# A change to a kernel

A Trainium2 kernel in Tile. Each change is traced through the code before it is run; then its result is given, and at the end why.

## The inputs

From the reference program:

~~~python
D_MODEL = 1024
BATCH = 1
SEQ = 1024
DEPTH = 2
DEC_BATCH = 8
DEC_SEQ = 4
PAST_LEN = 1024
PAGE_SIZE = 128
HEAD_DIM = 64
SB_HEADS = 8
SB_WIDTH = SB_HEADS * HEAD_DIM
SB_BIAS_INIT = -6.0
LRU_WIDTH = D_MODEL // 2
LRU_BLOCKS = 8
LRU_BLOCK_W = LRU_WIDTH // LRU_BLOCKS
CONV_W = 4
RGLRU_C = 8.0
DIL_HEADS = D_MODEL // HEAD_DIM
DIL_WIDTH = DIL_HEADS * HEAD_DIM
DIL_PAIRS = ((128, 1), (512, 4), (2048, 16))
DIL_MAX_WINDOW = 2048
D_FF = 4 * D_MODEL
REL_BUCKETS = 32
REL_MAX_DIST = 2048
Q_BLOCK = 128
NORM_EPS = 1e-6
N_EVEN = (DEPTH + 1) // 2
N_ODD = DEPTH // 2
AB_IN_WIDTH = 3 * SB_WIDTH + 2 * LRU_WIDTH
kernel_name = 'hybrid_sb_rglru_dilated_decode_step'
~~~

The reference program's inputs, by name, type and shape:

~~~text
x_prompt: float32 [1, 1024, 1024]
x_sample: float32 [8, 4, 1024]
cache_sb_k: float32 [1, 80, 128, 8, 64]
cache_sb_v: float32 [1, 80, 128, 8, 64]
state_conv: float32 [1, 8, 3, 512]
state_lru: float32 [1, 8, 512]
cache_dil_k: float32 [1, 8, 1024, 16, 64]
cache_dil_v: float32 [1, 8, 1024, 16, 64]
page_table: int32 [8, 8]
rel_bias: float32 [32, 16]
norm_mix: float32 [2, 1024]
norm_ffn: float32 [2, 1024]
norm_final: float32 [1024]
w_in_ab: float32 [1, 1024, 2560]
sb_bias: float32 [1, 8]
conv_w: float32 [1, 4, 512]
conv_b: float32 [1, 512]
lru_wa: float32 [1, 8, 64, 64]
lru_ba: float32 [1, 512]
lru_wx: float32 [1, 8, 64, 64]
lru_bx: float32 [1, 512]
lru_lambda: float32 [1, 512]
w_out_ab: float32 [1, 1024, 1024]
w_in_c: float32 [1, 1024, 3072]
w_out_c: float32 [1, 1024, 1024]
w_ff1: float32 [2, 1024, 4096]
w_ff2: float32 [2, 4096, 1024]
~~~

## The kernel

This version passes the check below. Parts that the changes do not touch are left out, as marked.

~~~python
from contextlib import ExitStack
from functools import partial
from bisect import bisect
from heapq import heappop, heappush
import numpy as np
import concourse.bass as bass
import concourse.tile as tile
from concourse import mybir
F = mybir.dt.float32
R = mybir.dt.float32r
I32 = mybir.dt.int32
AF = mybir.ActivationFunctionType
# ... lines 13 to 16 left out
SEQ = 1024
NS = 32
NT = SEQ + NS
# ... lines 20 to 27 left out
NV = 1160
PKW = 160
SQ2PI2 = 1.5957691216057308
def f32(ap):
    return ap.bitcast(F)
# ... lines 33 to 122 left out
class Pool:
# ... lines 124 to 130 left out
    def tile(self, shape, dtype, **kw):
        t = self.p.tile(shape, dtype, **kw)
        return self.clock.tile(t, (self.name, kw["tag"]), kw["bufs"]) if "tag" in kw else t
class Trunk:
# ... lines 135 to 162 left out
    def mm(self, out, w, x, start, stop):
        self.nc.tensor.matmul(out, w, x, start=start, stop=stop)
        n = int(np.prod(x.shape[1:]))
        m = int(np.prod(w.shape[1:]))
        self.passed(max(n, 2 * m) if x.dtype == R else max(4 * n, 4 * m), [out], [w, x])
# ... lines 168 to 181 left out
    def take(self, dtype=F, shape=(128, 512), n=1):
        return self.place("u", lambda: self.upool.tile(list(shape), dtype, name=self.nm("u"), tag="u", bufs=self.nu), n)
    def take_raw(self):
        return self.place("raw", lambda: self.upool.tile([128, 4, 128], F, name=self.nm("raw"), tag="raw", bufs=self.nraw))
    def take_pair(self):
        return self.place("U", lambda: self.upool.tile([128, 1024], R, name=self.nm("U"), tag="U", bufs=self.npair))
    def take_ps(self, shape, n=1):
# ... lines 189 to 246 left out
        return self.psum.tile(shape, F, name=self.nm(tag), tag=tag, bufs=bufs)
    def mm_ps(self, shape):
        return self.ps(shape, "mm", 2)
    def tr_ps(self, shape):
        return self.ps(shape, "tr", 4)
    def load_w(self, src, kb, cols):
        s, h, l = (self.wp.tile([128, kb, cols], d, name=self.nm("w"), tag="w", bufs=5) for d in (F, R, R))
        self.nc.sync.dma_start(s, src)
        return s, h, l
    def split_w(self, s, h, l):
        kb = h.shape[1]
        for c in (slice(0, kb // 2), slice(kb // 2, kb)):
            self.nc.scalar.activation(h[:, c], s[:, c], AF.Copy)
        self.nc.gpsimd.tensor_sub(l, s, f32(h))
    def weights(self, src, kb, cols, wait=0):
# ... lines 262 to 264 left out
    def mm3(self, ps, terms):
        n = len(terms)
        for i, (wh, wl, xh, xl) in enumerate(terms):
            mm = self.mm
            mm(ps, wh, xh, start=i == 0, stop=False)
            mm(ps, wh, xl, start=False, stop=False)
            mm(ps, wl, xh, start=False, stop=i == n - 1)
            if i < n - 1:
                yield 0, 0
    def new_x(self):
        xh = [self.xp.tile([128, NT], R, name=self.nm("xh"), tag="xh", bufs=8) for _ in range(8)]
        xl = [self.xp.tile([128, NT], R, name=self.nm("xl"), tag="xl", bufs=8) for _ in range(8)]
# ... lines 277 to 291 left out
    def norm_done(self, h, g, st):
        def done(m, s):
            if m == 7:
                self.norm_block(m, h[m], g, st, s)
            elif s.stop == NT:
                self.norm_block(m, h[m], g, st, slice(0, NT))
        return done
    def norm_finish(self, st):
        acc = st["acc"]
        rstd = st["rstd"] = self.rp.tile([128, NT], F, name=self.nm("rstd"), tag="rstd", bufs=1)
        def sums():
            ps = self.tr_ps([128, 9])
            for t in range(9):
                n = 128 if t < 8 else NS
                self.mm(ps[:n, t:t + 1], acc[:, t * 128:t * 128 + n], self.ones[:, 0:1],
# ... lines 307 to 311 left out
    def spread_rstd(self, r, rstd):
        nc = self.nc
        for c in range(3):
            pb = self.tr_ps([128, 384])
            w = 0
            for t in range(3 * c, 3 * c + 3):
                n = 128 if t < 8 else NS
                self.mm(pb[:, w:w + n], r[:n, t:t + 1].to_broadcast([n, 128]),
# ... lines 320 to 322 left out
    def rsqrt(self, ps, last=True):
# ... lines 324 to 385 left out
    def load_x(self, hs):
# ... lines 387 to 402 left out
        for j, nme in enumerate(("conv_b", "lru_ba", "lru_bx", "lru_lambda")):
# ... lines 404 to 434 left out
        for half in range(2):
            for k in range(8):
# ... lines 437 to 439 left out
                block(k, slice(half * 512, half * 512 + 512), p.rearrange("p a b -> p (a b)"), k)
            if half == 0:
# ... lines 442 to 444 left out
                for k in range(8):
                    block(k, slice(SEQ, NT), p[:, k, :], k)
# ... lines 447 to 457 left out
    def project(self, st, w, evac):
        wh, wl = w
        for c in range(3):
            s = slice(c * CW, (c + 1) * CW)
# ... lines 462 to 466 left out
            yield 0, self.slot("mm", 2)
# ... lines 468 to 470 left out
    def lru_phase(self, st, rstd):
        nc = self.nc
        V = self.vec
        with self.pool("lru") as lp:
            def T(tag, bufs=2, dtype=F, shape=(128, NT)):
                return lp.tile(list(shape), dtype, name=self.nm(tag), tag=tag, bufs=bufs)
# ... lines 477 to 527 left out
    def lru_conv(self, f, xr, oc, T):
# ... lines 529 to 531 left out
        xrs = xr[:, SEQ:].rearrange("p (b t) -> p b t", t=4)
# ... lines 533 to 537 left out
        xcs = xc[:, SEQ:].rearrange("p (b t) -> p b t", t=4)
        for j in (2, 1, 0):
            d = 3 - j
            nc.vector.scalar_tensor_tensor(xc[:, d:SEQ], xr[:, :SEQ - d], cw[j], xc[:, d:SEQ],
                                           op0=OP.mult, op1=OP.add)
            nc.vector.scalar_tensor_tensor(xcs, xp[:, :, j:j + 4], cw[j], xcs, op0=OP.mult, op1=OP.add)
        nc.gpsimd.tensor_copy(oc[:, f, 0:3], xr[:, SEQ - 3:SEQ])
        nc.gpsimd.tensor_copy(oc[:, f, 3:27].rearrange("p (b j) -> p b j", j=3), xrs[:, :, 1:4])
        return xc
    def lru_block(self, f, g, xc, bd, sp4, tiny, oc, T):
# ... lines 548 to 554 left out
        for dst, m, bc in ((u, bd[f], 37), (ig, bd[4 + f], 38)):
            for c in range(3):
                s = slice(c * CW, (c + 1) * CW)
                ps = self.tr_ps([128, CW])
                self.mm(ps, m, xc[:, s], start=True, stop=True)
                nc.scalar.activation(dst[:, s], ps, AF.Sigmoid, bias=V[:, bc:bc + 1])
        nc.scalar.activation(ge, ge, AF.Sigmoid, scale=SQ2PI2)
        nc.gpsimd.tensor_mul(ge, ge, g)
        a, z = T("a"), T("z")
        nc.scalar.activation(a, u, AF.Exp, scale=sp4[:, 1, f:f + 1])
        nc.scalar.activation(u, u, AF.Tanh, scale=sp4[:, 0, f:f + 1])
        nc.scalar.activation(z, u, AF.Abs_reciprocal_sqrt, bias=tiny)
        w, e = T("w"), T("e")
        nc.vector.tensor_scalar_add(w, u, 1.0)
        nc.vector.scalar_tensor_tensor(e, a, 1.0, w, op0=OP.add, op1=OP.mult)
        nc.vector.tensor_scalar(e, e, 0.25, -1.0, op0=OP.mult, op1=OP.add)
        nc.vector.scalar_tensor_tensor(e, a, 1.0, e, op0=OP.add, op1=OP.mult)
        nc.vector.tensor_mul(a, u, e)
        nc.scalar.activation(a, a, AF.Identity, scale=2.0, bias=1.0)
        y = w
        nc.vector.tensor_mul(y, u, z)
        nc.vector.tensor_mul(z, y, z)
        nc.vector.scalar_tensor_tensor(y, z, -3.0, y, op0=OP.add, op1=OP.mult)
        nc.vector.tensor_mul(y, y, e)
        nc.gpsimd.tensor_mul(ig, ig, xc)
        nc.vector.tensor_mul(y, y, ig)
        a0 = a[:, SEQ:].rearrange("p (b t) -> p b t", t=4)[:, :, 0]
        y0 = y[:, SEQ:].rearrange("p (b t) -> p b t", t=4)[:, :, 0]
        ah = T("ah", shape=(128, 8))
        nc.vector.tensor_mul(ah, a0, V[:, 24:32])
        nc.vector.tensor_add(y0, y0, ah)
        nc.vector.memset(a0, 0.0)
        h = T("hsc", 1)
        nc.vector.tensor_tensor_scan(h, a, y, 0.0, OP.mult, OP.add)
        nc.gpsimd.tensor_copy(oc[:, f, 27:28], h[:, SEQ - 1:SEQ])
        nc.gpsimd.tensor_copy(oc[:, f, 28:36], h[:, SEQ:].rearrange("p (b t) -> p b t", t=4)[:, :, 3])
        nc.vector.tensor_mul(ge, ge, h)
        nc.sync.dma_start(self.mix[0][4 + f], ge)
    def projections(self, st, rstd, win, width, pairs, T):
        nc = self.nc
        units = [(pp, nme, j * width + p * 128) for p, pp in enumerate(pairs)
                 for j, nme in enumerate(("q32", "k32", "v32"))]
        def load(u):
            w = self.load_w(win[:, :, units[u][2]:units[u][2] + 128], 8, 128)
            return w, self.after(14000, self.split_w, *w, need=w[:1], made=w[1:])
        nxt = st["w"] if "w" in st else load(0)
        for u, (pp, nme, _) in enumerate(units):
            (_, *w), ready = nxt
            yield 0, [ready]
            ready.run()
            if u + 1 < len(units):
                nxt = load(u + 1)
            def ev(ps, s):
                if s.start == 0:
                    pp[nme] = T(nme)
                if nme == "q32":
                    nc.vector.scalar_tensor_tensor(pp[nme][:, s], ps, 1.0 / 8, rstd[:, s], op0=OP.mult, op1=OP.mult)
                else:
                    nc.vector.tensor_mul(pp[nme][:, s], ps, rstd[:, s])
            yield from self.project(st, w, ev)
            if nme == "v32":
                yield None
    def split_pair(self, pp, T, far):
# ... lines 618 to 624 stand in the diff
        def rows(t, natural=False):
            if not far:
                return t
            if natural:
# ... lines 629 to 634 stand in the diff
        def split_k(c, x, kh):
            nc.scalar.activation(cut(kh, x, c), cut(k, x, c), AF.Copy)
            (nc.gpsimd if far and c else nc.vector).tensor_sub(cut(kh, 64 - x, c), cut(k, x, c), f32(cut(kh, x, c)))
        a, b = (0, qa), (64, qb)
        c, d = (0, ka), (64, kb)
        t = 0
        pp["split"] = []
        for f, o, e in ((split_q, 0, a), (split_k, 0, c), (split_q, 0, b), (split_k, 0, d),
# ... lines 643 to 649 stand in the diff
            nc.vector.tensor_sub(l, src[:, N], f32(h))
        pp["split_s"] = [self.after(0, split_s, pp[n + "sh"], pp[n + "sl"], src) for n, src in (("q", q), ("k", k))]
    def kv_out(self, pp, T, p, nme, dst, dss, far=False):
        nc = self.nc
        cs = slice(p * 128, (p + 1) * 128)
        if nme == "v32":
            pp["vlo"] = []
            v2 = pp["v2"] = T("v2", dtype=R, shape=(128, 8, 2, 2, HD))
        src = pp[nme]
        for hf in range(2):
            yield 0, [TR, U]
            ps = self.take_ps([128, 4, 128])
            for j in range(4):
                t = hf * 4 + j
                self.tr(ps[:, j, :], src[:, t * 128:(t + 1) * 128], self.ident)
            o = self.take(shape=(128, 4, 128), n=1 + (nme == "v32"))
            nc.scalar.activation(o, ps, AF.Copy)
            self.after(300, nc.sync.dma_start, dst[:, hf * 4:hf * 4 + 4, cs], o, drops=[o])
            if nme == "v32":
                ov = o.rearrange("p a (h d) -> p a h d", h=2)
                vh = v2[:, hf * 4:hf * 4 + 4, :, 0, :]
                nc.scalar.activation(vh, ps.rearrange("p a (h d) -> p a h d", h=2), AF.Copy)
                pp["vlo"].append(self.after(300, nc.gpsimd.tensor_sub, v2[:, hf * 4:hf * 4 + 4, :, 1, :], ov, f32(vh), drops=[o]))
            self.drop(ps)
        if far and nme == "v32":
            yield 0, [TR]
            ps = self.take_ps([128, 4, 128])
            rows = src[:, :512].rearrange("p (j r) -> p r j", r=4)
            for r in range(4):
                self.tr(ps[:, r, :], rows[:, r], self.ident)
            vf = pp["vf"] = T("vf", dtype=R, shape=(128, 4, 2, 2, HD))
            ov = ps.rearrange("p a (h d) -> p a h d", h=2)
            nc.scalar.activation(vf[:, :, :, 0], ov, AF.Copy)
            pp["vlo"].append(self.after(300, nc.vector.tensor_sub, vf[:, :, :, 1], ov, f32(vf[:, :, :, 0]), drops=[ps]))
        yield 0, [TR, U]
        ps = self.take_ps([NS, 128])
        self.tr(ps, src[:, SEQ:], self.ident)
        o = self.take(shape=(NS, 128), n=1 + (nme == "v32"))
        nc.scalar.activation(o, ps, AF.Copy)
        self.after(300, nc.sync.dma_start, dss[:, cs], o, drops=[o])
        if nme == "v32":
            nc.scalar.activation(pp["vsh"], ps, AF.Copy)
            pp["vlo"].append(self.after(300, nc.vector.tensor_sub, pp["vsl"], o, f32(pp["vsh"]), drops=[o]))
            pp["v_out"] = True
        else:
            pp["k_out"] = True
        self.drop(ps)
        yield 0, 0
# ... lines 698 to 706 stand in the diff
    @staticmethod
    def column(far, i, key):
        if far and i > 3:
            return 0 if key < 0 else (key - (2 if i == 4 else 3)) * 128
        return key * 128
    @staticmethod
    def tiles(far, g):
        if far and g == 2:
            return [[(4, 0, 256), (-1, 0, 256)], [(3, 0, 128), (5, 128, 256)]]
        if far and g == 3:
            return [[(4, 0, 256), (-1, 0, 256)], [(7, 128, 256)], [(5, 0, 256), (6, 0, 256)]]
        return [[(2 * k, 0, 256), (2 * k + 1, 128 if k == g else 0, 256)] for k in range(g + 1)]
    def transposed(self, g, blocks, w, far):
        nc = self.nc
        ps = self.take_ps([128, 512])
        n = 0
        for key, a, b in blocks:
            for qq in range(a // 128, b // 128):
                c = self.column(far, 2 * g + qq, key)
                self.tr(ps[:, n:n + 128], w[qq][:, c:c + 128], self.ident)
                n += 128
        hi, lo = (self.take(R) for _ in range(2))
        nc.scalar.activation(hi[:, :n], ps[:, :n], AF.Copy)
        return hi, lo, self.after(300, nc.vector.tensor_sub, lo[:, :n], ps[:, :n], f32(hi[:, :n]), drops=[ps])
    def weighted(self, p, pp, T, done, h, g, far, blocks, first, last, hi, lo, ready):
        nc = self.nc
        ready.run()
        for t in pp["vlo"]:
            t.run()
        if first:
            pp["pv"] = self.take_pv([128, 256])
        pv = pp["pv"]
        n = 0
        for j, (key, a, b) in enumerate(blocks):
            if key < 0:
                o = pv.rearrange("p (q r m) -> p r q m", q=2, r=4)
                x, y = (t[:, n:n + 256].rearrange("p (q r m) -> p r q m", q=2, r=4) for t in (hi, lo))
                for r in range(4):
                    vw = pp["vf"][:, 3 - r, h]
                    self.mm(o[:, r], vw.rearrange("p x d -> p (x d)"), x[:, r], start=False, stop=False)
                    self.mm(o[:64, r], vw[:, 0], y[:, r], start=False, stop=False)
            else:
                vw = pp["v2"][:, key, h].rearrange("p x d -> p (x d)")
                s = slice(n, n + b - a)
                self.mm(pv[:, a:b], vw, hi[:, s], start=first and j == 0, stop=False)
                self.mm(pv[:, a:b], vw, lo[:, s], start=False, stop=last and j == len(blocks) - 1)
            n += b - a
        self.drop(hi, lo)
        if last:
            o = T("o", shape=(64, 256), bufs=2)
            on = o.rearrange("p (q m r) -> p q r m", q=2, r=4)[:, :, ::-1] if far else o
            x, y = ((t.rearrange("p (q r m) -> p q r m", q=2, r=4) if far else t) for t in (pv[64:128], pv[0:64]))
            nc.scalar.activation(on, x, AF.Copy)
            def out():
                nc.vector.tensor_add(on, y, on)
                self.after(300, done, p, slice(h * 64, h * 64 + 64), slice(g * 256, (g + 1) * 256), o, need=[o])
            self.after(300, out, need=[on], drops=[pv])
    def sb_scores(self, pp, T, h, hg, i):
        nc = self.nc
        pos, neg = self.sbb[:, hg:hg + 1], self.sbb[:, SBH + hg:SBH + hg + 1]
        n = (i + 1) * 128
        s = T("sa", shape=(128, 768), bufs=2) if i // 2 % 2 == 0 else T("sb", shape=(128, 1024), bufs=2)
        f = T("f", bufs=2, shape=(128, SEQ))
        for t in pp["split"]:
            t.run()
        for c0 in range(0, n, 512):
            c1 = min(n, c0 + 512)
            yield 0, [TR]
            ps = self.take_ps([128, 512])
            self.qk_mm(ps, pp, h, i, c0, c1)
            nc.scalar.activation(f[:, c0:c1], ps[:, :c1 - c0], AF.Sigmoid, bias=neg, scale=-1.0)
            nc.scalar.activation(s[:, c0:c1], ps[:, :c1 - c0], AF.Sigmoid, bias=pos)
            self.drop(ps)
        def rest():
            nc.gpsimd.tensor_mul(s[:, n - 128:n], s[:, n - 128:n], self.tri)
            nc.vector.tensor_tensor_scan(f[:, :n][:, ::-1], f[:, :n][:, ::-1],
                                         self.ms[:, SEQ - n:][:, ::-1], 1.0, OP.mult, OP.max)
            (nc.gpsimd if i % 2 else nc.vector).tensor_mul(s[:, :n - 1], s[:, :n - 1], f[:, 1:n])
        return s, self.after(300, rest, need=[s, f], made=[s])
    def interleave(self, *gens):
        live = [[g, n, 0.0, ()] for g, n in gens]
        while live:
# ... lines 789 to 795 left out
            c0 = self.work
# ... lines 797 to 802 left out
            e[2] += self.work - c0
# ... lines 804 to 806 left out
    def heads(self, pairs, q_step, k_step, v_step, T, far, done, lag):
# ... lines 808 to 812 left out
        def group(p, pp, h, g, w):
            todo = self.tiles(far, g)
            for j, blocks in enumerate(todo):
# ... lines 816 to 823 left out
        for p, pp in enumerate(pairs):
# ... lines 825 to 843 left out
    def layer0(self, st, rstd):
        nc = self.nc
        win = self.i["w_in_ab"][0].rearrange("(k p) f -> p k f", p=128)
        ko, vo = (self.o[j].rearrange("a b (n p) h d -> p (a b n) (h d)", p=128) for j in (2, 3))
        kos, vos = (self.o[j].rearrange("a b t h d -> (a b t) (h d)") for j in (4, 5))
        with self.pool("smp0") as sp, self.pool("qkv0") as qkv:
            self.lru_phase(st, rstd)
            def TS(tag, bufs=1, dtype=F, shape=(128, NT)):
                return sp.tile(list(shape), dtype, name=self.nm(tag), tag=tag, bufs=bufs)
            smp = {n: TS(n, dtype=R, shape=(128, 4, NS)) for n in ("qsh", "qsl", "ksh", "ksl")}
            smp.update({n: TS(n, dtype=R, shape=(NS, 512)) for n in ("vsh", "vsl")})
            ats = TS("ats", shape=(128, 4, NS))
            with self.pool("pair0") as pool:
                def T(tag, bufs=1, dtype=F, shape=(128, NT)):
                    po = qkv if tag in ("q32", "k32", "v32") else pool
                    return po.tile(list(shape), dtype, name=self.nm(tag), tag=tag, bufs=bufs)
                self.work_tiles(pool, 18)
                self.ms = T("ms", shape=(128, SEQ))
                self.tri = T("tri", shape=(128, 128))
                nc.gpsimd.memset(self.ms, 0.0)
                nc.sync.dma_start(self.ms[:, SEQ - 128:], self.i["c_mask"])
                nc.vector.tensor_scalar(self.tri, self.ms[:, SEQ - 128:], -1.0, 1.0, op0=OP.mult, op1=OP.add)
                pps = []
                for p in range(4):
                    pp = {n: smp[n][:, p] for n in ("qsh", "qsl", "ksh", "ksl")}
                    pp.update({n: smp[n][:, p * 128:(p + 1) * 128] for n in ("vsh", "vsl")})
                    pps.append(pp)
                ops = [[None] * 8 for _ in range(2)]
                parts, last, first = [0] * 4, [], []
                def k_step(p, pp):
                    return self.kv_out(pp, T, p, "k32", ko, kos)
                def v_step(p, pp):
                    return self.kv_out(pp, T, p, "v32", vo, vos)
                def done(p, r, c, o):
                    if p < 3:
                        nc.sync.dma_start(self.mix[0][p][r, c], o)
                    else:
                        if not last:
                            last.append(T("v32"))
                        nc.sync.dma_start(last[0][r, c], o)
                    parts[p] += 1
                def x(tag, dtype=F, shape=(128, NT)):
                    return self.xp.tile(list(shape), dtype, name=self.nm("x"), tag=tag, bufs=8)
                def load(k, wait=0):
                    assert parts[k] == 8
                    a, b = (x(t, R) for t in ("xh", "xl"))
                    ops[0][k], ops[1][k] = a, b
                    r = []
                    e = nc.vector if k % 2 else nc.gpsimd
                    for c in (slice(0, 512), slice(512, SEQ)):
                        if k < 3:
                            raw = self.take()
                            nc.sync.dma_start(raw, self.mix[0][k][:, c])
                        else:
                            raw = last[0][:, c]
                        r += [self.after(wait, nc.scalar.activation, a[:, c], raw, AF.Copy),
                              self.after(wait + 300, e.tensor_sub, b[:, c], raw, f32(a[:, c]), drops=[raw] if k < 3 else [])]
                    return r
                def load_lru(k):
                    a, b, raw = (x(t, d) for t, d in (("xh", R), ("xl", R), (("xh", "xl")[k % 2], F)))
                    ops[0][k], ops[1][k] = a, b
                    nc.sync.dma_start(raw, self.mix[0][k])
                    return [self.after(0, nc.scalar.activation, a, raw, AF.Copy),
                            self.after(300, (nc.vector if k % 2 else nc.gpsimd).tensor_sub, b, raw, f32(a))]
# ... lines 908 to 913 stand in the diff
                        self.split_pair(pps[p], T, False)
                        if p < 3:
                            self.interleave((att, 106.6 if p else 85.8), (proj, 76))
                    sample = self.sb_samples(smp, pps[3], ats, T, x, load, lambda: first.append(
                        self.out_w(self.i["w_out_ab"][0], range(4), 0, 9000)))
                    early = self.early_out(0, self.i["w_out_ab"][0], ops, range(4, 8),
                                           load_lru, lambda k: True, ("q32", "k32"), pps[3], T)
                    self.interleave((att, 126), (sample, 340), (early, 95))
                    self.settle()
                    load(3)
                    self.settle()
            for k in range(4):
                self.split(ops, k, slice(0, 128), slice(SEQ, NT), ats[:, k])
        with self.pool("hres0", side="right") as self.hr:
            return self.finish_layer(0, ops, self.i["w_out_ab"][0], range(4), first[0])
    def reload_h(self, l):
        h = []
        for k in range(8):
            t = self.hr.tile([128, NT], F, name=self.nm("h"), tag="h", bufs=8)
            self.nc.sync.dma_start(t, self.hs[l][k])
            h.append(t)
        return h
    def early_out(self, l, wsrc, ops, ks, operand, come, tags, pp, T, spare=()):
        nc = self.nc
        wout = wsrc.rearrange("(k p) f -> p k f", p=128)
        n = len(ks)
        per = 2 if n <= 4 else 1
        def load(m):
            w = self.load_w(wout[:, ks[0]:ks[0] + n, m * 128:(m + per) * 128], n, per * 128)
            return w, self.after(14000 * per if m else 0, self.split_w, *w, need=w[:1], made=w[1:])
        hm, out = {}, {}
        def resid(m):
            if m < 8:
                k = m - len(spare)
                if k >= len(tags):
                    out[m - len(tags)].run()
                if k == 0:
                    for t in pp["split"] + pp["split_s"]:
                        t.run()
                hm[m] = spare[m]() if k < 0 else T(tags[k % len(tags)])
                nc.sync.dma_start(hm[m], self.hs[l][m])
        def gone(m):
            k = m - len(spare)
            return k < 1 or pp.get("v_out") or k == 1 and pp.get("k_out")
        def store(m):
            nc.sync.dma_start(self.hs[l][m], hm[m])
        split = []
        for k in ks:
            while not come(k):
                yield 0, 2000
            split += operand(k)
            yield 0, 6000 if l == 0 else 0
        nxt = load(0)
        yield 0, split + [nxt[1]]
        for t in split:
            t.run()
        resid(0)
        got = None
        for m in range(8):
            if m % per == 0:
                (_, *w), ready = nxt
# ... lines 975 to 988 left out
            c = slice(m % per * 128, m % per * 128 + 128)
# ... lines 990 to 999 left out
    def contract(self, w, ms, ks, xh, xl, h, done=None, ps=None):
        wh, wl = w
        for j, m in enumerate(ms):
            ev = self.add_to(h, m)
            cs = slice(j * 128, (j + 1) * 128)
            for c in range(3):
                s = slice(c * CW, (c + 1) * CW)
                p = (ps or self.mm_ps)([128, CW])
                yield from self.mm3(p, [(wh[:, q, cs], wl[:, q, cs], xh[k][:, s], xl[k][:, s])
                                         for q, k in enumerate(ks)])
# ... lines 1010 to 1012 left out
                yield 0, self.slot("mm", 2)
# ... lines 1014 to 1017 left out
    def finish_layer(self, l, ops, wsrc, ks, w):
# ... lines 1019 to 1021 left out
        per = 8 // len(ks)
# ... lines 1023 to 1025 left out
        with self.pool(f"mlp{l}") as hp:
# ... lines 1027 to 1036 left out
            for g in range(8):
                th = [hp.tile([128, NT], R, name=self.nm("th"), tag="th", bufs=6) for _ in range(4)]
                tl = [hp.tile([128, NT], R, name=self.nm("tl"), tag="tl", bufs=6) for _ in range(4)]
                for f in range(4):
                    c0 = (g * 4 + f) * 128
                    w = self.weights(w1[:, :, c0:c0 + 128], 8, 128)
# ... lines 1043 to 1073 left out
    def last_weights(self, w2):
        nc, hp = self.nc, self.hp
        ws = []
        for j in range(4):
# ... lines 1078 to 1081 left out
            s, a, b = (hp.tile([128, NT], d, name=self.nm("w"), tag=t, bufs=n)[:, :1024].rearrange(
                "p (k f) -> p k f", k=4) for d, t, n in ((F, ("acc", "sq")[j - 1], j), (R, "th", 6), (R, "tl", 6)))
# ... lines 1084 to 1087 left out
    def last_pass(self, ws, th, tl, h):
# ... lines 1089 to 1098 left out
        def turned(m, c, s):
# ... lines 1100 to 1104 left out
            f = slice(m * 128, (m + 1) * 128)
# ... lines 1106 to 1109 left out
        def finish(c):
            ps = self.ps([128, 3], "pv", 2)
            ts = range(3 * c, 3 * c + 3)
            for t in ts:
                n = 128 if t < 8 else NS
                self.mm(ps[:n, t - 3 * c:t - 3 * c + 1], acc[:, t * 128:t * 128 + n], self.ones[:, 0:1],
                        start=True, stop=True)
            r = self.rsqrt(ps, c == 2)
            for t in ts:
                n = 128 if t < 8 else NS
                rt = r[:n, t - 3 * c:t - 3 * c + 1]
                for f, e in ((slice(0, 512), 0), (slice(512, D), 1)):
# ... lines 1122 to 1126 left out
        for c in range(3):
            s = slice(c * 384, min(NT, (c + 1) * 384))
            n = s.stop - s.start
            for m in range(8):
                wh, wl = ws[m // 2]
                f = slice(m % 2 * 128, m % 2 * 128 + 128)
# ... lines 1133 to 1149 left out
    def sb_samples(self, smp, pp, ats, T, x, load, ahead):
# ... lines 1151 to 1153 left out
        def u(dtype=R, shape=(128, 512)):
            return self.take(dtype, shape)
# ... lines 1156 to 1173 left out
        qb = [x(t, R, (128, 3, 288)) for t in ("xh", "xl", "xl")]
        def queries(j):
            e = nc.gpsimd if j else nc.vector
            e.memset(f32(qb[j]), 0.0)
            n = min(3, 8 - 3 * j)
            qbv = qb[j].rearrange("p b (f s) -> p b f s", s=72)
            for h2 in range(2):
                r = slice(h2 * 64, h2 * 64 + 64)
# ... lines 1182 to 1209 left out
        def score(b, kb, kh, kl, ready):
# ... lines 1211 to 1218 left out
            for fb in range(4):
                lw = qb[b // 3][:, b % 3, fb * 64:(fb + 1) * 64]
                f = slice(fb * 128, (fb + 1) * 128)
                self.mm(z[:, c:c + 128], lw, kh[:, f], start=fb == 0, stop=False)
                self.mm(z[:, c:c + 128], lw, kl[:, f], start=False, stop=fb == 3)
            self.drop(kh, kl)
            if kb % 4 == 3:
                t = u(F, (32, 512))
                nc.scalar.activation(t, z[32:64], AF.Copy)
                rows = slice(b % 4 * 32, b % 4 * 32 + 32)
                nc.vector.tensor_add(zt[b // 4][rows, kb * 128 - 384:kb * 128 + 128], z[0:32], t)
                self.drop(t, z)
        def weights(half):
            zn = turn([64, 4, NS])
            for b in range(half * 4, half * 4 + 4):
                for fb in range(4):
                    lw = qb[b // 3][:, b % 3, fb * 64:(fb + 1) * 64]
                    self.mm(zn[:, b % 4], lw, smp["ksh"][:, fb], start=fb == 0, stop=False)
                    self.mm(zn[:, b % 4], lw, smp["ksl"][:, fb], start=False, stop=fb == 3)
# ... lines 1238 to 1240 left out
            for bl in range(4):
                nc.vector.tensor_add(s[bl * 32:bl * 32 + 32, SEQ:], zn[0:32, bl], t[:, bl])
# ... lines 1243 to 1245 left out
            def rest():
                nc.vector.tensor_mul(s[:, SEQ:], s[:, SEQ:], self.svalid[half])
                nc.vector.tensor_max(f[:, SEQ:], f[:, SEQ:], self.smask[half])
# ... lines 1249 to 1252 left out
        def spread(half, ready):
            yield 0, [ready]
            ready.run()
            ws = [x(t, R, (128, 4, 4, 64)) for t in ("xh", "xl")]
            ws.append(T("wn", dtype=R, shape=(NS, 1, 4, 64), bufs=2))
# ... lines 1258 to 1310 left out
        for b in range(8):
# ... lines 1312 to 1314 left out
            for kb in range(9):
# ... lines 1316 to 1330 left out
                self.mm(o, lw, vh, start=kb == 0, stop=False)
                self.mm(o, lw, vl, start=False, stop=kb == 8)
# ... lines 1333 to 1351 left out
    def bias_vec(self, oh, rb):
# ... lines 1353 to 1355 left out
        for c0 in range(0, NV, 512):
            c1 = min(NV, c0 + 512)
            ps = self.tr_ps([DLH, 512])
            self.mm(ps[:, :c1 - c0], rb, oh[:, c0:c1], start=True, stop=True)
            nc.vector.tensor_copy(o[:, c0:c1], ps[:, :c1 - c0])
# ... lines 1361 to 1365 left out
    def layer1(self, st, rstd):
        nc = self.nc
        win = self.i["w_in_c"][0].rearrange("(k p) f -> p k f", p=128)
        ko, vo = (self.o[j].rearrange("a b (n p) h d -> p (a b n) (h d)", p=128) for j in (10, 11))
        kos, vos = (self.o[j].rearrange("a b t h d -> (a b t) (h d)") for j in (12, 13))
        with self.pool("pair1") as pool:
            def T(tag, bufs=1, dtype=F, shape=(128, NT)):
                return pool.tile(list(shape), dtype, name=self.nm(tag), tag=tag, bufs=bufs)
            self.work_tiles(pool, 7, 4, 5)
            def small(pp):
                for n in ("ksh", "ksl"):
                    pp[n] = T(n, dtype=R, shape=(128, NS))
                pp["qs"], pp["vs"] = T("qs", dtype=R, shape=(128, 2, NS)), T("vs", dtype=R, shape=(NS, 2, 128))
                pp["qsh"], pp["qsl"] = (pp["qs"][:, x] for x in range(2))
                pp["vsh"], pp["vsl"] = (pp["vs"][:, x] for x in range(2))
            pps = [{} for _ in range(8)]
            def k_step(p, pp):
                return self.kv_out(pp, T, p, "k32", ko, kos)
            def v_step(p, pp):
                return self.kv_out(pp, T, p, "v32", vo, vos, True)
            ops, six = [[None] * 8 for _ in range(2)], []
            def load(k):
                raw = self.xp.tile([128, NT], F, name=self.nm("raw"), tag=("xh", "xl")[k % 2], bufs=8)
                a, b = (self.xp.tile([128, NT], R, name=self.nm("x"), tag=t, bufs=8) for t in ("xh", "xl"))
                for x, t in zip(ops, (a, b)):
                    x[k] = t
                assert parts[k] == 9
                nc.sync.dma_start(raw, self.mix[1][k])
                w = 0
                return (self.after(w, nc.scalar.activation, a, raw, AF.Copy),
                        self.after(w + 300, (nc.vector if k % 2 else nc.gpsimd).tensor_sub, b, raw, f32(a)))
            parts = [0] * 8
            def keep(p, r, c, o):
                nc.sync.dma_start(self.mix[1][p][r, c], o)
                parts[p] += 1
                if p == 6 and parts[p] == 9:
                    six.extend(load(6))
            def done(p, r, c, o):
                if p < 7:
                    keep(p, r, c, o)
                else:
                    for x in range(2):
                        if ops[x][7] is None:
                            for t in six:
                                t.run()
                            t = ops[x][7] = self.xp.tile([128, NT], R, name=self.nm("x"), tag=("xh", "xl")[x], bufs=8)
                            nc.gpsimd.memset(f32(t[:, 0:1]), 0.0)
                    self.split(ops, 7, r, c, o)
            att = self.heads(pps, lambda p, pp, h, i: self.dl_scores(pp, T, h, 2 * p + h, i),
                             k_step, v_step, T, True, done, 2)
            proj = self.projections(st, rstd, win, 1024, pps, T)
            smp = self.dl_samples(pps, T, keep)
            def spare(tag):
                return self.xp.tile([128, NT], F, name=self.nm("hm"), tag=tag, bufs=8)
            def last():
                for c in proj:
                    if c is None:
                        break
                    yield c
                yield from self.early_out(1, self.i["w_out_c"][0], ops, range(6), load, lambda k: parts[k] == 9,
                                          ("q32", "k32", "v32"), pps[7], T,
# ... lines 1427 to 1432 stand in the diff
                for p in range(8):
                    small(pps[p])
                    self.split_pair(pps[p], T, True)
                    gens = [(att, 85 if p else 80), (smp, 36)]
                    gens.append((proj, 76) if p < 6 else (late, 200 if p == 6 else 114))
                    self.interleave(*gens)
                self.interleave((att, 1))
                self.settle()
                first = self.out_w(self.i["w_out_c"][0], (6, 7), 0)
            self.split(ops, 7, slice(0, 128), slice(SEQ, NT), pps[7]["ats"])
        with self.pool("hres1", side="right") as self.hr:
            self.finish_layer(1, ops, self.i["w_out_c"][0], (6, 7), first)
    def softmax(self, L, n, mx, js):
        nc = self.nc
        j = js[0]
        if len(js) > 2:
            nc.vector.tensor_max(mx[:, j:j + 1], mx[:, j:j + 1], mx[:, js[2]:js[2] + 1])
        if len(js) > 1:
            nc.vector.tensor_scalar(mx[:, 3:4], mx[:, j:j + 1], mx[:, js[1]:js[1] + 1], -1.0, op0=OP.max, op1=OP.mult)
        else:
            nc.vector.tensor_scalar_mul(mx[:, 3:4], mx[:, j:j + 1], -1.0)
        def power():
            nc.scalar.activation(L[:, :n], L[:, :n], AF.Exp, bias=mx[:, 3:4], accum_out=mx[:, 4:5])
        def scale():
            first.run()
            nc.vector.reciprocal(mx[:, 0:1], mx[:, 4:5])
            nc.vector.tensor_scalar_mul(L[:, :n], L[:, :n], mx[:, 0:1])
        first = self.after(300, power, need=[mx])
        return self.after(2000 + 2 * n, scale, need=[mx], made=[L])
    def dl_scores(self, pp, T, h, hg, i):
        nc = self.nc
        tt, tf = self.tt[hg]
        far = i > 3
        n = self.blocks(True, i) * 128
        s = T("sa", shape=(128, 384), bufs=2) if i // 2 % 2 == 0 else T("sb", shape=(128, 640), bufs=2)
        mx = T("mx", bufs=4, shape=(128, 5))
        for t in pp["split"]:
            t.run()
        def put(p, c, z, bias, j):
            nc.vector.tensor_tensor_reduce(s[p, c:c + bias.shape[1]], z, bias, 1.0, NEG * 2, OP.add, OP.max,
                                           accum_out=mx[p, j:j + 1])
        for a in range(0, (i + 1) * 128, 512):
            b = min(a + 512, (i + 1) * 128)
            yield 0, [TR]
            ps = self.take_ps([128, 512])
            self.qk_mm(ps, pp, h, i, a, b)
            d = a
            if far and a == 0:
                nf, d, y = 96 if i == 4 else 128, 384 if i == 4 else 512, 224 - 32 * i
                for r in range(4):
                    p = slice(r * 32, r * 32 + 32)
                    put(p, 0, ps[p].rearrange("p (j r) -> p r j", r=4)[:, 3 - r, :nf], tf[p, y:y + nf], 0)
                if i == 4:
                    nc.vector.memset(s[:, nf:128], NEG)
            if d < b:
                x = 384 - 128 * i
                put(slice(0, 128), self.column(True, i, d // 128), ps[:, d - a:b - a], tt[:, x + d:x + b], 1 + a // 512)
            self.drop(ps)
        if i == 0:
            self.load_bias(T, hg + 1)
        return s, self.softmax(s, n, mx, (1,) if not far else (0, 1, 2) if i == 4 else (0, 2))
# ... lines 1494 to 1499 left out
    def dl_samples(self, pairs, T, keep):
        nc = self.nc
        kc, vc = (self.i[n][0].rearrange("b r h d -> b r (h d)") for n in ("cache_dil_k", "cache_dil_v"))
        qw = T("qw", dtype=R, shape=(128, 2 * 4 * 128))
        qn = T("qn", dtype=R, shape=(128, 128))
# ... lines 1505 to 1530 left out
        def loads():
            for p in range(len(pairs)):
                cs = slice(p * 128, (p + 1) * 128)
# ... lines 1534 to 1561 left out
        def scores(out, n):
            late = None
            for half in range(3):
# ... lines 1565 to 1576 left out
                if late:
# ... lines 1578 to 1580 left out
                    for i, (k, x) in enumerate((k, x) for k in range(4) for x in range(2)):
                        self.mm(out, qv[:, half - 1, k], late[x][:, k], start=half == 1 and i == 0,
# ... lines 1583 to 1591 left out
        for p, pp in enumerate(pairs):
            for t in pp["split_s"]:
                t.run()
            qs = f32(pp["qs"])
            for n in range(4):
                for b in range(4):
                    a = qv[b * 32:b * 32 + 32, 0, n, n // 2 * 32 + b * 4:]
                    nc.scalar.activation(
                        bass.AP(tensor=a.tensor, offset=a.offset, ap=[a.ap[0], [64, 2], [512 + 16, 2], [1, 4]]),
                        qs[n * 32:n * 32 + 32].rearrange("p x (f b t) -> p x f b t", f=2, b=4)[:, :, :, b], AF.Copy)
            for h in range(2):
                r = slice(h * 64, h * 64 + 64)
                nc.gpsimd.tensor_copy(nv[r, :, h], qs[r].rearrange("p x (b t) -> p x b t", t=4))
# ... lines 1605 to 1626 left out
            self.mm(z[:, 128:160], qn, pp["ksh"], start=True, stop=False)
            self.mm(z[:, 128:160], qn, pp["ksl"], start=False, stop=True)
# ... lines 1629 to 1644 left out
            ws = T("wst", dtype=R, shape=(128, 6, 144))
# ... lines 1646 to 1654 left out
            for sl, m in ((slice(0, 5), 128), (slice(5, 6), NS)):
# ... lines 1656 to 1666 left out
            def join(p, half, o, ats):
# ... lines 1668 to 1675 left out
                if half and p < 7:
                    self.after(300, keep, p, slice(0, 128), slice(SEQ, NT), ats, need=[ats])
            left = 10 - len(vs)
            for half in range(2):
                yield 0, [TR]
                o = self.take_ps([32, 4, 128])
                far, ready = vs.pop(0)
                yield 0, [ready]
                ready.run()
                for b in range(half * 4, half * 4 + 4):
                    v, ready = vs.pop(0)
                    yield 0, [ready]
                    ready.run()
                    if left and len(vs) < 2:
                        yield from value()
                        left -= 1
                    for kb in range(6):
                        m = 128 if kb < 5 else NS
                        parts = [t[:, x * 512 + c:x * 512 + c + 128] for t, c in ((v, kb % 4 * 128), (far, b % 4 * 128))
                                 for x in range(2)][kb // 4 * 2:][:2] if kb < 5 else (pp["vsh"], pp["vsl"])
                        for x in range(2):
                            self.mm(o[:, b % 4], ws[:m, kb, b * 16:b * 16 + 32], parts[x], start=kb == x == 0,
                                    stop=kb == 5 and x == 1)
                    self.drop(v)
                    if left and len(vs) < 2:
                        yield from value()
                        left -= 1
                    yield 0, 0
                self.drop(far)
                self.after(300, join, p, half, o, ats, need=[o])
            yield None
def constants():
    c_id = np.eye(128, dtype=np.float32)
    p = np.arange(128)
    c_mask = (p[None, :] >= p[:, None]).astype(np.float32)
    pk = np.zeros((128, PKW), np.float32)
    col = np.arange(32)
    for half in range(2):
        ok = (col[None, :] // 4 == half * 4 + p[:, None] // 32) & (col[None, :] % 4 < p[:, None] % 4)
        pk[:, 64 * half:64 * half + 32] = ~ok
        pk[:, 64 * half + 32:64 * half + 64] = ok
    pk[:64, 128:160] = np.where(col[None, :] // 4 == p[:64, None] % 32 // 4, 0.0, NEG)
    dist = 1027 - np.arange(NV)
    df = np.maximum(dist.astype(np.float32), np.float32(1.0))
    large = 16 + (np.log(df / np.float32(16)) / np.float32(np.log(128.0)) * np.float32(16)).astype(np.int32)
    bucket = np.where(dist < 16, dist, np.minimum(large, 31))
    count = (dist <= 128).astype(int) + ((dist % 4 == 0) & (dist <= 512)) + ((dist % 16 == 0) & (dist <= 2048))
    oh = np.zeros((33, NV), np.float32)
    for y in range(NV):
        if dist[y] >= 0 and count[y] > 0:
            oh[bucket[y], y] = 1.0
            oh[32, y] = np.log(np.float32(count[y]))
        else:
            oh[32, y] = NEG
    return {"c_id": c_id, "c_mask": c_mask, "c_pack": pk, "c_oneh": oh}
_INS = ["x_prompt", "x_sample", "cache_sb_k", "cache_sb_v", "state_conv", "state_lru", "cache_dil_k", "cache_dil_v",
        "page_table", "rel_bias", "norm_mix", "norm_ffn", "norm_final", "w_in_ab", "sb_bias", "conv_w", "conv_b",
        "lru_wa", "lru_ba", "lru_wx", "lru_bx", "lru_lambda", "w_out_ab", "w_in_c", "w_out_c", "w_ff1", "w_ff2"]
_OUTS = [(1, 1024, 1024), (8, 4, 1024), (1, 1, 1024, 8, 64), (1, 1, 1024, 8, 64), (1, 8, 4, 8, 64), (1, 8, 4, 8, 64),
         (1, 1, 3, 512), (1, 8, 3, 512), (1, 1, 512), (1, 8, 512), (1, 1, 1024, 16, 64), (1, 1, 1024, 16, 64),
         (1, 8, 4, 16, 64), (1, 8, 4, 16, 64)]
# ... lines 1737 to 1743 stand in the diff
    for n, a in arrays.items():
        key = n[3:-5] if n.startswith("in_") else n
        ins[key] = nc.dram_tensor(n, a.shape, mybir.dt.from_np(a.dtype), kind="ExternalInput").ap()
    outs = [nc.dram_tensor(f"out_{j}_dram", s, F, kind="ExternalOutput").ap() for j, s in enumerate(_OUTS)]
    with tile.TileContext(nc) as tc:
        Trunk(tc, ins, outs).run()
    r = run_bass_kernel_spmd(nc, [arrays], core_ids=[0])
    return tuple(r.results[0][f"out_{j}_dram"] for j in range(len(_OUTS)))
~~~

## The check

Each version is built for the chip and then run in the instruction-level simulator with its race detector on. The run must end, and the outputs must be finite and agree with the reference within bounds. A version can fail by a data race, a semaphore race, a deadlock, NaN or inf, wrong values, a read of memory that it has not written, or a refusal by the build. The simulator fills memory that was never written with NaN and refuses most reads of bytes that still belong to an earlier tile. Tile gives a tile its slot at its first write; tiles of one tag take their slots in the order in which the code first writes them, while other ready work may be reordered; a deadlock over slots is found when the kernel is built. The race detector takes semaphore waits and drains, with what follows from them, as order. Queue order serves between TensorE's matmuls and transposes, except in the row-tile case below; on another engine it does not order a compute instruction's write after an earlier compute instruction's read, whatever the distance. It also counts as data races, when nothing orders them, two engines on one PSUM bank and 32-partition quadrant, reads included; two matmuls from different row tiles of one tiling mode into one bank and quadrant; and two Pool instructions in which different Q7 cores both read or both write the same 16 partitions, the cores being counted from each operand's start partition. A wait on an engine's compute instruction covers its earlier compute instructions. Most reads of SBUF or PSUM bytes last written under another tensor's name are refused, padding included.

## Change 1, to the kernel above

~~~diff
--- before.py
+++ after.py
@@ -618,7 +618,7 @@
         nc = self.nc
         q, k, v = pp["q32"], pp["k32"], pp["v32"]
         qa, qb = (T(n, dtype=R, shape=(128, SEQ)) for n in ("qa", "qb"))
-        ql = T("ql", dtype=R, shape=(128, SEQ))
+        qla, qlb = self.qlow
         ka, kb = (T(n, dtype=R, shape=(128, SEQ)) for n in ("ka", "kb"))
         def cut(t, lo, c):
             return t[lo:lo + 64, c:c + 512]
@@ -629,6 +629,7 @@
                 return t.rearrange("p (a m r) -> p a r m", a=4, r=4)[:, :, ::-1]
             return t.rearrange("p (a r m) -> p a r m", a=4, r=4)
         def split_q(c, x, qh):
+            ql = qlb if x else qla
             nc.scalar.activation(rows(cut(qh, x, c)), rows(cut(q, x, c), True), AF.Copy)
             nc.vector.tensor_copy(cut(qh, 64 - x, c), f32(cut(qh, x, c)))
             nc.gpsimd.tensor_sub(rows(cut(ql, x, c)), rows(cut(q, x, c), True), f32(rows(cut(qh, x, c))))
@@ -643,7 +644,7 @@
                         (split_q, 512, a), (split_q, 512, b), (split_k, 512, c), (split_k, 512, d)):
             pp["split"].append(self.after(t, f, o, *e))
             t += 2000
-        pp.update(qa=qa, qb=qb, ql=ql, ka=ka, kb=kb)
+        pp.update(qa=qa, qb=qb, ka=ka, kb=kb)
         N = slice(SEQ, NT)
         def split_s(h, l, src):
             nc.scalar.activation(h, src[:, N], AF.Copy)
@@ -698,9 +699,12 @@
     def qk_mm(self, ps, pp, h, i, c0, c1):
         qs = slice(i * 128, (i + 1) * 128)
         q, k = (pp["qa"], pp["ka"]) if h == 0 else (pp["qb"], pp["kb"])
-        r = slice(h * 64, h * 64 + 64)
         self.mm(ps[:, :c1 - c0], q[:, qs], k[:, c0:c1], start=True, stop=False)
-        self.mm(ps[:, :c1 - c0], pp["ql"][r, qs], k[r, c0:c1], start=False, stop=True)
+        self.mm(ps[:, :c1 - c0], self.qlow[h][:, qs], k[:, c0:c1], start=False, stop=True)
+    def low_queries(self, T):
+        self.qlow = [T(f"ql{h}", dtype=R, shape=(128, SEQ)) for h in range(2)]
+        for h, t in enumerate(self.qlow):
+            self.nc.gpsimd.memset(f32(t[64 - 64 * h:128 - 64 * h]), 0.0)
     @staticmethod
     def blocks(far, i):
         return max(3, i - 2) if far and i > 3 else i + 1
@@ -908,6 +912,7 @@
                 att = self.heads(pps, lambda p, pp, h, i: self.sb_scores(pp, T, h, 2 * p + h, i),
                                  k_step, v_step, T, False, done, 2)
                 proj = self.projections(st, rstd, win, 512, pps, T)
+                self.low_queries(T)
                 with self.manual():
                     self.interleave((proj, 1))
                     for p in range(4):
@@ -1427,6 +1432,7 @@
                                           [partial(spare, t) for t in ("xh", "xl")])
             late = last()
             self.tt = {}
+            self.low_queries(T)
             with self.manual():
                 self.load_bias(T, 0)
                 self.interleave((proj, 1))
@@ -1737,7 +1743,7 @@
 def kernel(**inputs):
     import concourse.bacc as bacc
     from concourse.bass_utils import run_bass_kernel_spmd
-    nc = bacc.Bacc("TRN2", target_bir_lowering=False, num_devices=1)
+    nc = bacc.Bacc("TRN2", target_bir_lowering=False, num_devices=1, dynamic_dma_scratch_size=1024)
     arrays = {f"in_{n}_dram": np.ascontiguousarray(inputs[n]) for n in _INS}
     arrays.update(constants())
     ins = {}
~~~

### Trace

1. Hunks in order.
- `split_pair`: the per-pair tile `ql` (R, [128, 1024], 4 KiB per partition) is gone. `qla, qlb = self.qlow` are taken instead.
- `split_q`: the low-part destination becomes `qlb if x else qla`.
- `pp.update`: key `ql` is dropped.
- `qk_mm`: the second matmul goes from 64 rows to 128 rows, with `self.qlow[h][:, qs]` and the full `k[:, c0:c1]`.
- New `low_queries`: tags `ql0` and `ql1`, [128, 1024] R, with a Pool memset of one half of each.
- `layer0` and `layer1`: one call each, before `manual()`.
- `Bacc`: `dynamic_dma_scratch_size=1024`.

2. Which rows does each low tile hold? The split entries are `a, b = (0, qa), (64, qb)`.
- For `a`, x=0, so `ql = qla` and `cut(ql, 0, c)` is rows 0..63, with columns 0..511 when c=0 and 512..1023 when c=512.
- For `b`, x=64, so `ql = qlb` and the rows are 64..127.
- Memset h=0 covers `t[64:128]` of `ql0`. Memset h=1 covers `t[0:64]` of `ql1`.
- Data and zeros are disjoint, and together they fill all 128 rows and 1024 columns. No byte read by the matmul is left unwritten.

3. Is the product the same? For h=0, `split_k` at x=0 writes the high part of k to `ka` rows 0..63 and the low part to rows 64..127 (`cut(kh, 64 - x, c)`).
- The first matmul gives q_hi·(k_hi + k_lo).
- The second now gives q_lo·k_hi from rows 0..63 plus 0·k_lo from rows 64..127.
- For h=1, `kb` holds k_hi in rows 64..127 and k_lo in rows 0..63, and `ql1` is zero in rows 0..63.
- The added term is zero provided k_lo is finite. The first matmul already reads the same `k[:, c0:c1]` over all 128 rows, so no new bytes of k are read. The value is unchanged.

4. Shapes in `qk_mm`. For i=0: qs = 0..127, c0=0, c1=128, stationary [128,128], moving [128,128]. For i=5, second trip: qs = 640..767, c0=512, c1=768, moving [128,256]. For i=7, second trip: qs = 896..1023, c 512..1023, output 512 fp32, one bank. The start/stop flags are unchanged. Both matmuls now span all four row groups, so there is no pair of different row tiles within this group. That removes a half-height matmul and adds none.

5. The far layout in `layer1`: `rows(cut(ql, x, c))` permutes the 512 columns inside the 64-row cut, in the same way as for `qh`. The zero half is constant along columns, so the permutation does not matter to it. The dim-0 range stays at 64 partitions.

6. Is the persistent tile overwritten too early? Earlier, each pair took a fresh `ql` from a one-slot tag (default `bufs=1` in both T functions). Now pair 1's `split_q` writes `ql0` rows 0..63, which pair 0's scores read.
- If pair 0's scores were emitted after pair 1's write, they would read pair 1's data. That is a question of values, not of slots.
- `qa`, `qb`, `ka` and `kb` are still one-slot tags. `split_q(0, 0, qa)` first writes pair 1's `qa` with its activation, in the same call that writes `qla`, and before it.
- A pair-0 score emitted after that write would still hold the old `qa` slot, and the write would have to wait for it, in the unchanged part too. The second entry of the same kind, `split_q(0, 64, qb)`, does the same with `qb` and `qlb`.
- The loop `for p in range(4)` calls `split_pair` only after the previous `interleave` of `att`, and `sb_scores` runs `pp["split"]` before its first `qk_mm`.
- So emission order puts every pair-p read before pair-p+1 writes. Tile records write-after-read on `ql0` and `ql1` and places the Pool wait on TensorE. The c=512 calls come later still.

7. Within a pair: is the Pool subtraction ordered before the matmul? `t.run()` for every split precedes `self.qk_mm`, and Tile tracks the access through `self.qlow[h][:, qs]`. The memset was emitted before `with self.manual()`, hence before any reader. A Tile dependency on the memset exists for the first matmul of each head. For later ones, waiting on a later Pool instruction covers it.

8. Pool against Pool: memset `ql0[64:128]` against `tensor_sub` into `ql0[0:64]` has no shared partitions. For `ql1` the halves are reversed and again disjoint. Different cores do not write the same 16 partitions of one of these tiles.

9. Operand legality. `memset(f32(...), 0.0)` goes to SBUF, starting at partition 64 or 0 with 64 partitions. The passing `queries` writes zeros through `f32(qb[j])` before matmuls read that R tile, so zeros by an F view feed an R matmul there too. Zero is exact in either form. The Pool engine touches no PSUM.

10. Names. `self.qlow` is set in `layer0` inside pool `pair0` after the `proj` generator is made and before `split_pair`. In `layer1` it is reassigned from pool `pair1` before its first `split_pair`, so no stale `pair0` tile is used. `heads` receives a lambda that looks `self.qlow` up when run. `split_s` uses `q` and `k` only. No printed line still reads `pp["ql"]`. The sample code in the left-out lines is not visible.

11. Space. Two tags of 4 KiB replace one: +4096 bytes per partition in each of the two pools. The scratch goes from the 16 KiB the Trainium skill's SBUF page gives for the descriptor carveout to 1024 bytes, if the argument counts bytes per partition: 15360 bytes freed against 4096 added. The full total cannot be formed, since many tags are left out, but net use falls by 11264 bytes.

12. Does the smaller scratch break a DMA? The Trainium skill's DMA page says the carveout holds rings for DMAs issued from GpSimd only, while SP and ACT DMAs never use it. Every DMA printed here is `nc.sync.dma_start`. The page-table reads of `sb_samples` are left out. If those are Pool gathers, a small ring might be too short, with a build refusal or a stall. No printed line shows one, so this remains the residual risk.

13. Weighing. The layout, zero halves, write-after-read and names close on printed lines. The riskiest new access is the full-height read `self.qlow[h][:, qs]` of a tile that outlives its pair. It is closed by the memset in `low_queries` for the unused half, and by the emission order and Tile's write-after-read wait of step 6 for the reuse order. What stays open is the scratch size against unseen Pool DMAs. The forecast is a pass, with a build refusal as the next candidate.

Verdict before the run: it passes the check (chance of passing: 80 in 100).

### Result

The version passed the check. It also gave the right result on a Trainium2 chip.

## Why change 1 passed

A near version was refused by the build:

~~~text
ValueError: Not enough space for pool "pair0" with 98.5 kb per partition, max_allocated=0 in MemoryType.SB. There was 96.15625 kb per partition left
  Pool allocated at kernel.py:127
  line 1755, in kernel: Trunk(tc, ins, outs).run()
  line 341, in run: with ExitStack() as es:
  line 130, in __exit__: return self.pool.__exit__(*a)
~~~

From that version to this one:

~~~diff
--- before.py
+++ after.py
@@ -1744,5 +1744,5 @@
     import concourse.bacc as bacc
     from concourse.bass_utils import run_bass_kernel_spmd
-    nc = bacc.Bacc("TRN2", target_bir_lowering=False, num_devices=1)
+    nc = bacc.Bacc("TRN2", target_bir_lowering=False, num_devices=1, dynamic_dma_scratch_size=1024)
     arrays = {f"in_{n}_dram": np.ascontiguousarray(inputs[n]) for n in _INS}
     arrays.update(constants())
~~~

The easiest place to break was space in `pair0`. `low_queries` puts `ql0` and `ql1` there, 4 KiB per partition each, where one 4 KiB `ql` stood.

The near version, which differs only in lacking `dynamic_dma_scratch_size=1024`, asked for 98.5 KiB with 96.15625 left: 2.34375 short. Without the extra 4 KiB the need is 94.5, which fits by 1.65625. The skill's SBUF page gives a 16 KiB descriptor carveout. If the argument is bytes per partition, it returns 15 KiB, likely leaving 111.15625 for 98.5. The message gives the need and the space left; the size returned is an inference.

The values hold because `ka` and `kb` carry the high part of k in one half and the low part in the other. The full-height second matmul therefore keeps the old product only if the other half of `self.qlow[h]` is zero. `memset(f32(t[64 - 64 * h:128 - 64 * h]), 0.0)` writes exactly the half that `split_q` never writes, before the first pair's scores. This rule comes from the code. Dropping the memset was not run.

The trace in hindsight. Step 11 decided it: 15360 bytes freed against 4096 added, net 11264, agrees with a shortfall of 2.34375 KiB that the argument cures. It did not see that the growth alone would overflow `pair0`, as it could not form the total. Steps 2 and 3 close the zero halves and the product. Step 6 takes the end of each pair's scores from the call order, while the body of `heads` is left out. Step 12's doubt about a short descriptor ring is settled for this kernel by the simulator pass and the right result on the chip; whether the left-out lines issue Pool DMAs stays unseen.

To carry over. When one shared tile becomes two full-height, zero-padded tiles, check that memset and data halves together cover every row the matmul reads, and set the added bytes per partition against what the same change frees, here the DMA scratch.
